# A change to a kernel

A Trainium2 kernel in raw Bass. Each change is traced through the code before it is run; then its result is given, and at the end why.

## The inputs

From the reference program:

~~~python
D_MODEL = 1024
BATCH = 1
SEQ = 256
DEPTH = 1
GRID_W = 64
CTX_LEN = 256
NORM_EPS = 1e-6
N_MOD = 6
NA_HEADS = 16
NA_HEAD_DIM = 64
NA_WIDTH = NA_HEADS * NA_HEAD_DIM
NA_KH = 8
NA_KW = 16
ROPE_BASE = 10000.0
SSD_WIDTH = 2 * D_MODEL
SSD_HEAD_DIM = 64
SSD_HEADS = SSD_WIDTH // SSD_HEAD_DIM
SSD_GROUPS = 4
SSD_STATE = 128
SSD_CONV = 5
SSD_CHUNK = 128
SSD_XBC = SSD_WIDTH + 2 * SSD_GROUPS * SSD_STATE
N_EXPERTS = 16
EXPERT_FF = 2048
EC_CAPACITY_FACTOR = 2
IN_COLS = 3 * NA_WIDTH + SSD_WIDTH + SSD_XBC + 2 * SSD_HEADS + 2 * D_MODEL
DEPTH_2 = 2
HEAD_DIM = 64
A_HEADS = 4
A_VDIM = 2 * HEAD_DIM
B_HEADS = 8
B_BRANCHES = ((128, 1), (512, 4), (2048, 16))
B_BLOCK = 128
C_HEADS = 16
C_Q_RANK = 384
C_KV_RANK = 256
C_NOPE = 64
C_ROPE = 32
C_VDIM = 64
C_SCALE = (C_NOPE + C_ROPE) ** -0.5
IDX_HEADS = 8
IDX_DIM = 64
IDX_ROPE = 32
TOPK_MAX = 256
Q_BLOCK = 128
D_FF = 4 * D_MODEL
PLE_DIM = 256
ROPE_THETA = 10000.0
EPS = 1e-6
N_EVEN = (DEPTH_2 + 1) // 2
F32 = jnp.float32
def setup_inputs(seed=0):
    out = dict(first_inputs(seed))
    for name, value in second_inputs(seed + 1).items():
        if name != "x":
            out[name + "_2"] = value
    return out
def setup_inputs(seed=0):
    import zlib
    import numpy as np
    out = dict(_drawn_inputs(seed))
    spreads = {}
    factors = {'norm_post_ffn': 3.268,
     'na_rpb': 7.136,
     'ssd_d_skip': 4.442,
     'g_cq_2': 2.743,
     'g_ckv_2': 5.435}
    for name, (base, spread) in spreads.items():
        noise = np.random.default_rng([zlib.crc32(name.encode()), seed]).standard_normal(out[name].shape)
        drawn = base * np.exp(spread * noise) if base else spread * noise
        out[name] = jnp.asarray(drawn.astype(out[name].dtype))
    for name, factor in factors.items():
        out[name] = (out[name] * factor).astype(out[name].dtype)
    return out
~~~

## The kernel

This version passes the check below. Parts that the changes do not touch are left out, as marked.

~~~python
from contextlib import ExitStack
import numpy as np
import concourse.bass as bass
from concourse import mybir
F32 = mybir.dt.float32
F32R = mybir.dt.float32r
ALU = mybir.AluOpType
ACT = mybir.ActivationFunctionType
AX = mybir.AxisListType
P = 128
L = 256
TT = L // P
# ... lines 13 to 17 left out
SLOTS = 4
SLOT = 4096
WORK = 29120
NA_HEADS, GRID_W, NA_KH, NA_KW = 16, 64, 8, 16
SSD_W, SSD_HEADS, SSD_G, SSD_N, CONV = 2048, 32, 4, 128, 5
# ... lines 23 to 26 left out
C_HEADS, CQ, CKV, CROPE, CNOPE = 16, 384, 256, 32, 64
IDX_HEADS, TOPK = 8, 64
C_SCALE = (CNOPE + CROPE) ** -0.5
DFF = 4096
# ... lines 31 to 46 left out
def constants():
# ... lines 48 to 72 left out
    ab = table(lambda d: tok, 32, 64, 64)
# ... lines 74 to 145 left out
def build(nc, d, out):
    es = ExitStack()
    with es:
        def sb(name, shape, dt=F32):
            return es.enter_context(nc.sbuf_tensor(name, shape, dt))
        def sem(name):
            return es.enter_context(nc.semaphore(name))
        next_byte = lambda: -(-nc.sbuf_base // 32) * 32
        ring_at = next_byte()
        ring = sb("ring", [P, SLOTS, SLOT])
        ring_parts = nc.alloc_sbuf_tensor_at("ring_parts", [P, SLOTS, SLOT], F32R, offset=ring_at)
# ... lines 157 to 181 left out
        bank = [es.enter_context(nc.psum_tensor(f"bank{i}", [P, 512], F32)) for i in range(8)]
# ... lines 183 to 195 left out
            def take(self, *dims):
                n = int(np.prod(dims))
                v = work[:, self.at:self.at + n]
                self.at += n
                assert self.at <= self.end, self.at
                if len(dims) == 1:
                    return v
                names = "abcde"[:len(dims)]
                return v.rearrange(f"p ({' '.join(names)}) -> p {' '.join(names)}", **dict(zip(names, dims)))
        consts_in = sem("consts_in")
        tables_in = sem("tables_in")
        x_in = sem("x_in")
        slot_full = [sem(f"slot_full{i}") for i in range(SLOTS)]
        chunk_used = sem("chunk_used")
        stage_end = sem("stage_end")
        eps_ready = sem("eps_ready")
        gemm_ready, gemm_freed = sem("gemm_ready"), sem("gemm_freed")
        rows_ready = sem("rows_ready")
        dve_step, act_step, pool_step = sem("dve_step"), sem("act_step"), sem("pool_step")
        grow_in, grow_loaded = sem("grow_in"), sem("grow_loaded")
        sT_ready, ada_ready, ada_copied, ada_cols, ada_done = (sem(n) for n in (
            "sT_ready", "ada_ready", "ada_copied", "ada_cols", "ada_done"))
        pads_ready, first_turned = sem("pads_ready"), sem("first_turned")
        gdiag_ready, grow_ready = sem("gdiag_ready"), sem("grow_ready")
        sq_done, std_done, xn_done, tr_ready = (sem(n) for n in ("sq_done", "std_done", "xn_done", "tr_ready"))
        post_std, x_done, norm_std, norm_done, turn_ready = (sem(n) for n in (
            "post_std", "x_done", "norm_std", "norm_done", "turn_ready"))
        raw_ready, swap_ready, swap_freed, rope_done = (sem(n) for n in (
            "raw_ready", "swap_ready", "swap_freed", "rope_done"))
        bias_in = [sem(f"bias_in{i}") for i in range(BIASES)]
        att_scores, att_biased, att_exp, att_probs, att_turned, att_copied, att_out, att_stored = (sem(n) for n in (
            "att_scores", "att_biased", "att_exp", "att_probs", "att_turned", "att_copied", "att_out", "att_stored"))
        counts = {}
        def stepper(eng, s):
            def link(ins):
                counts[id(s)] = counts.get(id(s), 0) + 1
                ins.then_inc(s, 1)
                eng.wait_ge(s, counts[id(s)])
# ... lines 234 to 241 left out
        GROUP, groups = {}, 0
# ... lines 243 to 249 left out
        CHUNK, chunks, NAME_OF = {}, [], {}
        used = [0]
        SPLIT = []
        def chunk(name, src, kt, n, released=None, split=False):
# ... lines 254 to 271 left out
        def token_chunks(name, w, c0, group_end):
            for u in range(2):
                chunk(f"{name}_{u}", rows_of(w, 512 * u, 512 * u + 512, c0, c0 + 512), 4, 512, (gemm_ready, group_end) if u else None, True)
        def narrow_chunk(name, c0, n, group_end):
            chunk(name, rows_of(d["w_in"], 0, D, c0, c0 + n), KT, n, (gemm_ready, group_end), True)
        for h in (0, 1):
            for i, t in enumerate("qkv"):
# ... lines 279 to 282 left out
                for n, _ in ADA_AFTER[f"{t}{h}"]:
# ... lines 284 to 310 left out
        FIRST_EXPERT = len(chunks)
        UPS, DOWNS = DFF // 256, DFF // 512
        chunks.extend([None] * (12 * NE))
        DOWN_ORDER = ([(i, h) for i in range(DOWNS - 2) for h in range(2)]
                      + [(i, h) for h in range(2) for i in (DOWNS - 2, DOWNS - 1)])
        def second_layer_chunks(l, w_o):
            rows_chunks(f"o{l}", w_o)
            for i in range(UPS):
                chunk(f"up{l}{i}", rows_of(d["w_mlp_in"][l], 0, D, 256 * i, 256 * i + 256), KT, 256,
                      (gemm_ready, GROUP[f"up{l}"] + 2 * i + 2), True)
# ... lines 321 to 330 left out
        for i, n in enumerate(("aq", "ak", "av", "bq", "bk", "bv")):
# ... lines 332 to 344 left out
        def slot(name):
            c = CHUNK[name]
            _, kt, n, _ = chunks[c]
            return ring[:, c % SLOTS, 0:kt * n].rearrange("p (t n) -> p t n", t=kt)
        hi_made, lo_made = sem("hi_made"), sem("lo_made")
        def halves_of(name, memory):
            c = CHUNK[name]
            _, kt, n, _ = chunks[c]
            return [memory[:, c % SLOTS, i * SLOT // 2:i * SLOT // 2 + kt * n] for i in range(2)]
        def split_upper(act, name):
# ... lines 355 to 364 stand in the diff
                split(eng, later)
        def split_chunk(pe, name):
            _, kt, n, _ = chunks[CHUNK[name]]
            pe.wait_ge(lo_made, SPLIT.index(name) + 1)
            lo, hi = (x.rearrange("p (t n) -> p t n", t=kt) for x in halves_of(name, ring_parts))
            return hi, lo
# ... lines 371 to 378 left out
        def wait_chunk(pe, name):
            c = CHUNK[name]
            pe.wait_ge(slot_full[c % SLOTS], slot_count(c))
        def feat_groups(pe, name, blocks, rows, t0, t1, first, n_groups):
            for i in range(n_groups):
                n, block = first + i, blocks + i
                w = split_chunk(pe, name if name in CHUNK else f"{name}_{block // 2}")
# ... lines 386 to 392 left out
        def token_groups(pe, name, rows, tiles, first):
            for u in range(2):
                w = split_chunk(pe, f"{name}_{u}")
# ... lines 396 to 406 left out
        def feat_groups_whole(pe, name, blocks, act, t0, t1, first, n_groups):
            w = slot(name)
            wait_chunk(pe, name)
            kt = chunks[CHUNK[name]][1]
            for i in range(n_groups):
# ... lines 412 to 414 left out
                for k in range(kt):
                    last = pe.matmul(bank[n % 4][:, 0:t1 - t0], w[:, k, (blocks + i) * P:(blocks + i + 1) * P],
                                     act[:, k, t0:t1], start=k == 0, stop=k == kt - 1)
                last.then_inc(gemm_ready, 1)
        def token_groups_whole(pe, name, act, tiles, width, first):
            w = slot(name)
            wait_chunk(pe, name)
            kt = chunks[CHUNK[name]][1]
            for i in tiles:
# ... lines 424 to 426 left out
                for k in range(kt):
                    last = pe.matmul(bank[n % 4][:, 0:width], act[:, k, i * P:(i + 1) * P], w[:, k, 0:width],
                                     start=k == 0, stop=k == kt - 1)
# ... lines 430 to 499 left out
        def norm_dve(dve, end, t):
# ... lines 501 to 503 left out
            dve.wait_ge(norm_std, 2 * NORMED.index(end) + t + 1)
            link(dve.reciprocal(small[:, c:c + 1], small[:, c - 1:c]))
            dve.tensor_scalar(xnm[:, t, :], xres[:, t, :], small[:, c:c + 1], None, ALU.mult).then_inc(norm_done, 1)
        def turn_tile(pe, end, t):
            if end in NORMED:
                pe.wait_ge(norm_done, 2 * NORMED.index(end) + t + 1)
# ... lines 510 to 517 left out
        def turned_tile(dve, end, t, mul=None, add=None, parts=False):
            link = stepper(dve, dve_step)
            for j in range(2):
# ... lines 521 to 525 left out
                elif add is None:
# ... lines 527 to 531 left out
                    for k in range(4):
                        i = 4 * j + k
                        dve.scalar_tensor_tensor(hn_lo[:, i, t * P:(t + 1) * P], src[:, k, :], mul[:, i:i + 1],
                                                 hn_hi[:, i, t * P:(t + 1) * P], ALU.mult, ALU.subtract)
                else:
                    for k in range(4):
                        i = 4 * j + k
                        ins = dve.tensor_scalar(dst[:, k, :], src[:, k, :], mul[:, i:i + 1], add[:, i:i + 1], ALU.mult, ALU.add)
                    if t == 0 and j == 1:
                        ins.then_inc(first_turned, 1)
# ... lines 542 to 549 left out
        def close_dve(dve, end, tmp, mul=None, add=None, parts=False, together=False):
            link = stepper(dve, dve_step)
            def residual(t):
                c = 36 + 8 * t
                dve.wait_ge(post_std, 2 * POSTED.index(end) + t + 1)
# ... lines 555 to 581 left out
        whole_made, upper_made = sem("whole_made"), sem("upper_made")
        mul1_ready = sem("mul1_ready")
        x_tiles = [x_early[:, t, :] for t in range(TT)] + [ctx_in[:, t, :] for t in range(TT)]
        def ada_act(act):
# ... lines 586 to 593 left out
            split_after(split_upper, act, "ada1")
# ... lines 595 to 602 left out
            split_after(split_upper, act, "ada2")
        def lower_rows(eng, k):
            eng.wait_ge(upper_made, 2 * k + 2)
# ... lines 606 to 612 stand in the diff
            wait_chunk(pe, f"ada{i}")
            w = slot(f"ada{i}")
            for k in range(KT):
# ... lines 616 to 629 left out
        def ada_dve(dve):
# ... lines 631 to 649 left out
            for k in range(KT):
# ... lines 651 to 653 left out
                for i, m in enumerate((mod, modc)):
# ... lines 655 to 689 left out
        def grow_out(copy, eng, i):
            for h in range(2):
                eng.wait_ge(grow_ready, 2 * i + h + 1)
                copy(grow[:, 512 * h:512 * h + 512], bank[4 + h][:, :]).then_inc(grow_in, 1)
# ... lines 694 to 697 left out
        def rope_act(act, group, extra=None):
# ... lines 699 to 707 left out
            act.copy(raw[:, n % 2, :], bank[group % 4][:, 0:L]).then_inc(gemm_freed, 1)
# ... lines 709 to 723 left out
        def rope_dve(dve, cos, sin, outs):
# ... lines 725 to 733 left out
            for i, (dst, p0, p1) in enumerate(outs):
                ins = dve.tensor_tensor(dst, rp[p0:p1, 0, :], rp[p0:p1, 1, :], ALU.add)
                if i < len(outs) - 1:
                    link(ins)
            ins.then_inc(rope_done, 1)
# ... lines 739 to 773 left out
        def att_dve(dve, A, after, lam_of=None, between={}):
# ... lines 775 to 810 left out
        def att_act(act, A, turned_free, between={}):
            n = A.units * A.parts
            for step in range(n + AHEAD):
# ... lines 814 to 823 left out
                if 0 <= i < n and i % A.parts == A.parts - 1:
# ... lines 825 to 828 left out
                    act.copy(A.turned(u), A.turned_bank(u)[:, 0:k * P].rearrange("p (k q) -> p k q", q=P)).then_inc(att_copied, 1)
# ... lines 830 to 865 left out
        zero_ready = sem("zero_ready")
        NA = []
        for hf in (0, 1):
# ... lines 869 to 877 left out
        def na_proj_pe(pe, hf):
            def ada_sets(t):
                for name, _ in ADA_AFTER[f"{t}{hf}"]:
# ... lines 881 to 887 left out
        def na_proj_act(act, hf):
            def ada_sets(t):
                for name, _ in ADA_AFTER[f"{t}{hf}"]:
                    n = GROUP[name]
                    act.wait_ge(gemm_ready, n + 1)
                    act.copy(ada_more[:, int(name[3:]) - ADA_FIRST, :], bank[n % 4][:, :]).then_inc(gemm_freed, 1)
            for b in range(4):
                rope_act(act, GROUP[f"q{hf}"] + b)
                if b % 2:
                    split_after(split_upper, act, f"q{hf}_{b // 2}")
            ada_sets("q")
            for b in range(4):
                g = GROUP[f"k{hf}"] + b
                rope_act(act, g, (kT[:, b, L:2 * L], bank[g % 4][:, L:2 * L]))
                if b % 2:
                    split_after(split_upper, act, f"k{hf}_{b // 2}")
            ada_sets("k")
            for i in range(4):
                g = GROUP[f"v{hf}"] + i
# ... lines 907 to 916 stand in the diff
            def split(name):
                return lambda act: split_upper(act, name)
            return {6 + 3 * i: split(name) for i, name in enumerate(next_splits(hf))}
        def na_proj_dve(dve, hf):
            link = stepper(dve, dve_step)
            if hf == 0:
# ... lines 923 to 930 stand in the diff
                pool.wait_ge(zero_ready, 1)
            for h in range(8 * hf + first, 8 * hf + last):
# ... lines 933 to 972 left out
        (dt_abs, dt_exp, dt_one, dt_ln, dt_ready, acs_ready, acs_done, at_ready, wct_done, at_done, negA_done, ctxw_done,
         sums_out) = (sem(n) for n in (
            "dt_abs", "dt_exp", "dt_one", "dt_ln", "dt_ready", "acs_ready", "acs_done", "at_ready", "wct_done", "at_done",
            "negA_done", "ctxw_done", "sums_out"))
        (pad_zero, conv_done, conv_silu, xt_ready, xt_done, xw_done, h0_ready, h0_done, yoff_ready, yoff_done, cb_ready,
         cb_done, seg_added, seg_exp, seg_done, y_ready, y_gated, y_sq, y_tot, y_std, y_norm) = (sem(n) for n in (
# ... lines 979 to 981 left out
        seg_added_b = sem("seg_added_b")
        abc_in = [sem(f"abc_in{i}") for i in range(2)]
# ... lines 984 to 998 left out
        def dt_sums(pe):
            pe.wait_ge(dt_ready, 1)
            F, B = slice(0, 32), slice(32, 64)
            def total(col, terms):
                for i, (m, tile, cols) in enumerate(terms):
# ... lines 1004 to 1070 left out
                c = 32 * dr + n
                eng.tensor_scalar(Em[:, n % EMS, c0:c1, :].rearrange("p c l -> p (c l)"), abc[:, n % 2, dr, l0:l0 + (c1 - c0) * P],
                                  nacs[:, s, c:c + 1], 0.0, ALU.add, ALU.min).then_inc(done, 1)
# ... lines 1074 to 1098 stand in the diff
                        pool.wait_ge(seg_added_b, 2 * n - 2)
# ... lines 1100 to 1106 stand in the diff
            nb = GB * g + blk
            o = bank[4 + blk % 2]
            if side == 0:
# ... lines 1110 to 1128 left out
        def ssd_pe(pe):
            dt_product(pe)
            for g in range(SSD_G + 1):
# ... lines 1132 to 1142 left out
                if g == SSD_G:
                    for i in range(GH, EARLY_GATES):
# ... lines 1145 to 1193 left out
        def ssd_act(act):
# ... lines 1195 to 1198 left out
            def take_block(g, b):
# ... lines 1200 to 1206 left out
                act.copy(cin[:, m % 2, 0:s, 2:L + 2], bank[n % 4][:, 0:s * L].rearrange("p (s l) -> p s l", s=s)).then_inc(gemm_freed, 1)
# ... lines 1208 to 1225 left out
            def take_gate(i):
                n = GROUP["gates"] + i
                act.wait_ge(gemm_ready, n + 1)
                act.copy(gT[:, i, :], bank[n % 4][:, 0:L]).then_inc(gemm_freed, 1)
# ... lines 1230 to 1233 left out
            for g in range(SSD_G + 1):
# ... lines 1235 to 1270 left out
                act.copy(bst, bank[6][:, 0:2 * P].rearrange("p (t n) -> p t n", t=TT)).then_inc(xt_done, 1)
                gate(2)
                for dr in range(2):
                    act.wait_ge(h0_ready, 2 * g + dr + 1)
                    act.copy(h0[:, dr, :], bank[6 + dr][:, :]).then_inc(h0_done, 1)
# ... lines 1276 to 1278 left out
        def ssd_dve(dve):
# ... lines 1280 to 1283 left out
            def convolve(g, b):
# ... lines 1285 to 1291 left out
                for k in range(1, CONV):
                    ins = dve.scalar_tensor_tensor(c, x[:, :, k:k + L], pc("conv_w", m * CONV + k), c, ALU.mult, ALU.add)
                    if k < CONV - 1:
                        link(ins)
                ins.then_inc(conv_done, 1)
# ... lines 1297 to 1312 left out
            for g in range(SSD_G + 1):
                for i in range(GH):
# ... lines 1315 to 1325 left out
                    if g == SSD_G and i in LAST_SPLITS:
                        if i == 0:
                            dve.wait_ge(lo_made, SPLIT.index("gates_1"))
# ... lines 1329 to 1335 left out
                if g < SSD_G:
                    for i in range(4):
# ... lines 1338 to 1346 left out
                        for dr in range(2):
                            h = slice(32 * dr + GH * g, 32 * dr + GH * g + GH)
                            if i < 2:
                                ins = dve.tensor_tensor(per_head(xdt[:, dr, i, :]), src, spread(dtv[:, i, h]), ALU.mult)
                                if dr == 0:
                                    link(ins)
                            else:
                                ins = dve.tensor_tensor(per_head(xw[:, dr, i - 2, :]), src, spread(wctx[:, i - 2, h]), ALU.mult)
                                ins.then_inc(xw_done, 1)
                        if i >= 2:
                            dve.wait_ge(xw_done, 4 * g + 2 * (i - 1))
                            ins = dve.drain()
                        ins.then_inc(xt_done, 1)
# ... lines 1360 to 1370 left out
                if g < SSD_G:
                    for i in range(2):
                        add_decays(dve, GH * g + i, 0, seg_added)
                    for t in range(TT):
                        dve.wait_ge(yoff_ready, 2 * g + t + 1)
                        for dr in range(2):
                            w = spread(eacs[:, t, 32 * dr + GH * g:32 * dr + GH * g + GH])
                            link(dve.tensor_tensor(per_head(yo2), per_head(bank[4 + 2 * t + dr][:, :]), w, ALU.mult))
                            ins = dve.tensor_tensor(yoff[:, t, :], yoff[:, t, :], yo2, ALU.add)
                            if dr == 0:
                                link(ins)
                        ins.then_inc(yoff_done, 1)
# ... lines 1383 to 1393 left out
        merged = sem("merged")
        o_rounded, o_made, y_rounded, y_made = sem("o_rounded"), sem("o_made"), sem("y_rounded"), sem("y_made")
# ... lines 1396 to 1405 left out
        def merge_pe(pe):
            feat_groups(pe, "gates", EARLY_GATES, hT, 0, L, GROUP["gates"] + EARLY_GATES, 16 - EARLY_GATES)
# ... lines 1408 to 1429 left out
            turn_tile(pe, MERGE, 0)
            pe.wait_ge(first_turned, 1)
# ... lines 1432 to 1442 stand in the diff
            act.activation(gT[:, 0:EARLY_GATES, :], gT[:, 0:EARLY_GATES, :], ACT.Sigmoid)
            for i in range(EARLY_GATES, 16):
# ... lines 1445 to 1447 left out
                if i % 2:
                    split_after(split_upper, act, f"gates_{i // 2}")
            act.dma_start(xres, d["x"].rearrange("(t p) n -> p t n", p=P)).then_inc(x_in, 16)
            for i in range(2):
                h = slice(8 * i, 8 * i + 8)
                act.copy(yT_hi[:, h, :], yT[:, h, :]).then_inc(y_rounded, 1)
            for name in MERGE_UNITS:
                split_upper(act, name)
# ... lines 1456 to 1474 stand in the diff
                dve.tensor_tensor(ut[:, i % 2, :], bank[n % 4][:, 0:L], gT[:, 8 + i, :], ALU.mult).then_inc(gemm_freed, 1)
                dve.wait_ge(gemm_freed, n + 1)
# ... lines 1477 to 1482 stand in the diff
        r5 = Region(AFTER_N + KT * L)
        tmp5 = r5.take(4, 512)
# ... lines 1485 to 1503 left out
        (logits_ready, aff_max, aff_exp, aff_done, affT_ready, place_ready, code_ready, pick_ready, gather_ready, gather_read,
         pgt_ready, pgt_done, pgate_done, zero_pg, xn_rounded, xn_split) = (sem(n) for n in (
             "logits_ready", "aff_max", "aff_exp", "aff_done", "affT_ready", "place_ready", "code_ready", "pick_ready",
             "gather_ready", "gather_read", "pgt_ready", "pgt_done", "pgate_done", "zero_pg", "xn_rounded", "xn_split"))
        (expert_used, gate_ready, up_ready, down_ready, xg_staged, pg_staged, gate_acted, hid_done, hid_turned, hid_copied,
         yo_done, scattered) = (sem(n) for n in (
             "expert_used", "gate_ready", "up_ready", "down_ready", "xg_staged", "pg_staged", "gate_acted", "hid_done",
             "hid_turned", "hid_copied", "yo_done", "scattered"))
        def route_act(act):
# ... lines 1513 to 1516 left out
            act.copy(xn_hi[:, :, :], xnm).then_inc(xn_rounded, 1)
            grow_out(act.copy, act, 1)
            for g in range(8):
                act.wait_ge(pgt_ready, g + 1)
                act.copy(PgT.rearrange("p e l -> p (e l)")[:, 512 * g:512 * g + 512], bank[4 + g % 2][:, :]).then_inc(pgt_done, 1)
# ... lines 1522 to 1549 left out
        def route_pool(pool):
            pool.memset(pg, 0.0)
            pool.wait_ge(xn_rounded, 1)
            pool.tensor_tensor(xn_lo[:, :, :], xnm, xn_hi[:, :, :], ALU.subtract).then_inc(xn_split, 1)
# ... lines 1554 to 1595 left out
        def expert_slot(k, kt):
            return ring[:, (FE + k) % SLOTS, :].rearrange("p (t n) -> p t n", t=kt)
# ... lines 1598 to 1646 left out
        def experts_act(act):
            act.sem_inc(gate_acted, 1)
            act.sem_inc(yo_done, 1)
            with act.Fori(0, NE // 2) as i:
                for e2 in range(2):
# ... lines 1652 to 1655 left out
                    act.copy(hidT[:, e2, :], bank[2][:, :]).then_inc(hid_copied, 1)
                    act.wait_ge(down_ready, e + 1)
                    act.copy(yo[:, e2, :], bank[3][:, :]).then_inc(yo_done, 1)
        def experts_dve(dve):
# ... lines 1660 to 1663 left out
            with dve.Fori(0, NE // 2) as i:
                for e2 in range(2):
# ... lines 1666 to 1670 left out
                        dve.tensor_scalar(pg[p0:p0 + 64, e2, half, :], PgT[p0:p0 + 64, bass.ds(e, 1), :].rearrange("p e l -> p (e l)"),
                                          1.0, None, ALU.mult).then_inc(pg_staged, 1)
                    dve.wait_ge(gate_acted, e + 2)
# ... lines 1674 to 1685 stand in the diff
        gterm = rm.take(2, 512)
        pT = rm.take(2, L)
        def mlp_pe(pe, l):
            rows = hn_hi, hn_lo
            for i in range(UPS):
                w = split_chunk(pe, f"up{l}{i}")
                for b in range(2):
                    n = GROUP[f"up{l}"] + 2 * i + b
# ... lines 1694 to 1698 left out
            hid = hid_hi, hid_lo
            def part(i, h, t):
                w = split_chunk(pe, f"dn{l}{i}{h}")
                for k in range(4):
                    last = product3(pe, bank[4 + 2 * t + h][:, :], [x[:, 4 * i + k, t * P:(t + 1) * P] for x in hid], [x[:, k, :] for x in w],
# ... lines 1704 to 1715 stand in the diff
                        turn_tile(pe, MLP + 3 * l, 0)
                    last = part(DOWNS - 2, h, t)
                    if t == 1:
# ... lines 1719 to 1721 left out
        def units_of(l):
            return [f"up{l}{i}" for i in range(UPS)] + [f"dn{l}{i}{h}" for i, h in DOWN_ORDER]
        SPLIT_EARLY = 2
# ... lines 1725 to 1773 stand in the diff
            w = slot(f"pp{l}")
            n = GROUP[f"ple{l}"]
            for t in range(TT):
# ... lines 1777 to 1827 left out
        qz_ab = {t: r6.take(4, 2, L) for t in "ab"}
        k_ab = {t: r6.take(4, L) for t in "ab"}
        v_ab = {t: r6.take(TT, 512) for t in "ab"}
# ... lines 1831 to 1836 left out
        lam_sum, lam_exp, av_ready, av_stored, sub_sum, sub_std, sub_done, sub_ready, sub_out = (sem(n) for n in (
# ... lines 1838 to 1845 left out
        def ab_proj_pe(pe):
            for t in "ab":
                for m in "qk":
                    roped_groups(pe, t + m, (hn_hi, hn_lo), L, "swap32", lambda: None)
                token_groups(pe, t + "v", (hn_hi, hn_lo), TT, GROUP[t + "v"])
# ... lines 1851 to 1862 stand in the diff
                for m in "qk":
                    for b in range(4):
                        rope_act(act, GROUP[t + m] + b)
                        if b % 2:
                            ab_split(split_upper, act, f"{t}{m}_{b // 2}")
                for i in range(TT):
                    n = GROUP[t + "v"] + i
                    act.wait_ge(gemm_ready, n + 1)
                    act.copy(v_ab[t][:, i, :], bank[n % 4][:, :]).then_inc(gemm_freed, 1)
                for u in range(2):
                    ab_split(split_upper, act, f"{t}v_{u}")
            act.wait_ge(lam_sum, 2)
# ... lines 1875 to 1889 stand in the diff
                                         op0=ALU.mult, op1=ALU.add, accum_out=lam[:, i:i + 1]).then_inc(lam_sum, 1)
            dve.wait_ge(lam_exp, 1)
            link(dve.tensor_tensor(lam[:, 4:5], lam[:, 2:3], lam[:, 3:4], ALU.subtract))
            link(dve.tensor_scalar(lam[:, 5:6], lam[:, 4:5], -1.0, -LAM_INIT, ALU.mult, ALU.add))
        def ab_att_pe(pe):
            def scores_a(pe, i, b):
                u, m = i // 2, i % 2
                h, qt = u // 2, u % 2
                return pe.matmul(b[:, 0:causal_w(u)], qz_ab["a"][:, h, m, qt * P:(qt + 1) * P], k_ab["a"][:, h, 0:causal_w(u)],
# ... lines 1899 to 1917 left out
            def scores_b(pe, u, b):
                h, qt = u // 2, u % 2
                return pe.matmul(b[:, 0:causal_w(u)], qz_ab["b"][:, h // 2, h % 2, qt * P:(qt + 1) * P], k_ab["b"][:, h // 2, 0:causal_w(u)],
# ... lines 1921 to 1982 left out
        q_rotated, sel_done = sem("q_rotated"), sem("sel_done")
        (c_std, c_norm, c_rot, ct_ready, ct_out, ix_ready, ix_relu, ix_added) = (sem(n) for n in (
# ... lines 1985 to 2036 left out
        def c_act(act):
            link = stepper(act, act_step)
            junk = acc.rearrange("p t l -> p (t l)")
            for i in range(4):
# ... lines 2041 to 2044 left out
                act.copy(cct[:, t, 512 * c:512 * c + w], bank[n % 4][:, 0:w]).then_inc(gemm_freed, 1)
# ... lines 2046 to 2053 left out
            for b in range(C_HEADS // 2):
# ... lines 2055 to 2057 left out
                act.copy(k_c[64:128, 2 * b + 1, :], bank[n % 4][64:128, 0:L]).then_inc(gemm_freed, 1)
            for n in range(2 * IDX_HEADS):
# ... lines 2060 to 2063 left out
                act.activation(relu[:, n % 2, 0:w], bank[4 + n % 2][:, 0:w], ACT.Relu).then_inc(ix_relu, 1)
            for i in range(4):
# ... lines 2066 to 2068 left out
                act.copy(v_c[:, t, 512 * h:512 * h + 512], bank[n % 4][:, :]).then_inc(gemm_freed, 1)
            for h in range(C_HEADS):
                n = GROUP["uq"] + h
                act.wait_ge(gemm_ready, n + 1)
                act.copy(q_c[:, h, :], bank[n % 4][:, 0:L]).then_inc(gemm_freed, 1)
# ... lines 2074 to 2081 left out
        def c_dve(dve):
            link = stepper(dve, dve_step)
            def turned_block(i):
                b = bank[6 + i % 2]
                dve.wait_ge(ct_ready, i + 1)
                if 2 <= i < 5:
                    ins = dve.tensor_scalar(cqT[:, i - 2, :], b[:, 0:L], pc("cq", i - 2), None, ALU.mult)
                elif i >= 5:
                    ins = dve.tensor_scalar(ckvT[:, i - 5, :], b[:, 0:L], pc("ckv", i - 5), None, ALU.mult)
                elif i == 0:
                    for odd in range(2):
                        p = slice(64 - 64 * odd, 128 - 64 * odd)
                        ins = dve.tensor_copy(k_c[p, odd:C_HEADS:2, :], b[p, 0:L].unsqueeze(1).broadcast_to([64, C_HEADS // 2, L]))
                        if not odd:
                            link(ins)
                else:
                    ins = dve.tensor_copy(kiT, b[:, 0:L])
                ins.then_inc(ct_out, 1)
# ... lines 2100 to 2152 left out
        out_in = sem("out_in")
# ... lines 2154 to 2156 left out
        def _(sp):
# ... lines 2158 to 2160 left out
            def load(c):
                src, kt, n, _ = chunks[c]
                if c >= SLOTS and chunks[c - SLOTS] is not None:
                    sp.wait_ge(*chunks[c - SLOTS][3])
# ... lines 2165 to 2184 left out
            def load_expert(e, first):
                for k, (src, kt) in enumerate(expert_sources(e)):
                    if k < 4:
                        sp.wait_ge(*(chunks[FE - SLOTS + k][3] if first else expert_left(8 + k, e - 1)))
# ... lines 2189 to 2191 left out
                    sp.dma_start(ring[:, s, :].rearrange("p (t n) -> p t n", t=kt), src).then_inc(slot_full[s], 16)
# ... lines 2193 to 2203 left out
        def _(pe):
# ... lines 2205 to 2235 left out
        def _(act):
# ... lines 2237 to 2251 left out
            for l in range(2):
                if l == 0:
                    split_upper(act, "aq_0")
# ... lines 2255 to 2258 left out
                    split_upper(act, "aq_1")
# ... lines 2260 to 2271 left out
        def _(dve):
# ... lines 2273 to 2303 left out
        @block.gpsimd
        def _(pool):
            ada_pool(pool)
# ... lines 2307 to 2332 stand in the diff
                    split_early_pool(pool, 0)
                    end_stage(pool, "pool")
                    pool.dma_start(tab[:, 0:3, :], d["tab"][:, 8:11, :]).then_inc(tab_in, 16)
                else:
                    load_grow(pool, 2)
                    c_pool(pool)
# ... lines 2339 to 2345 stand in the diff
def kernel(**inputs):
    import concourse.bacc as bacc
# ... lines 2348 to 2355 left out
~~~

## The check

Each version is built for the chip and then run in the instruction-level simulator with its race detector on. The run must end, and the outputs must be finite and agree with the reference within bounds. A version can fail by a data race, a semaphore race, a deadlock, NaN or inf, wrong values, a read of memory that it has not written, or a refusal by the build. The simulator fills memory that was never written with NaN and refuses most reads of bytes that still belong to an earlier tile.

## Change 1, to the kernel above

~~~diff
--- before.py
+++ after.py
@@ -355,10 +355,19 @@
             c = CHUNK[name]
             act.wait_ge(slot_full[c % SLOTS], slot_count(c))
             act.copy(halves_of(name, ring_parts)[1], halves_of(name, ring)[0]).then_inc(hi_made, 1)
-        def split_lower(pool, name):
+        def split_lower(dve, name):
             lo, hi = halves_of(name, ring_parts)
+            dve.wait_ge(hi_made, SPLIT.index(name) + 1)
+            dve.tensor_tensor(lo, halves_of(name, ring)[0], hi, ALU.subtract).then_inc(lo_made, 1)
+        PIECE = 512
+        def split_lower_pool(pool, name):
+            lo, hi = halves_of(name, ring_parts)
+            whole = halves_of(name, ring)[0]
+            _, kt, n, _ = chunks[CHUNK[name]]
             pool.wait_ge(hi_made, SPLIT.index(name) + 1)
-            pool.tensor_tensor(lo, halves_of(name, ring)[0], hi, ALU.subtract).then_inc(lo_made, 1)
+            for c in range(0, kt * n, PIECE):
+                ins = pool.tensor_tensor(lo[:, c:c + PIECE], whole[:, c:c + PIECE], hi[:, c:c + PIECE], ALU.subtract)
+            ins.then_inc(lo_made, 1)
         def split_after(split, eng, name):
             later = NAME_OF.get(CHUNK[name] + 3)
             if later in SPLIT:
@@ -606,7 +615,7 @@
             eng.wait_ge(whole_made, 2 * k + 2)
             eng.tensor_tensor(hT_lo[:, k, :], h_whole[:, k, :], hT_hi[:, k, :], ALU.subtract)
         def ada_pool(pool):
-            split_after(split_lower, pool, "ada1")
+            split_after(split_lower_pool, pool, "ada1")
             for k in range(0, KT, 2):
                 lower_rows(pool, k)
         def ada_set(pe, i, b):
@@ -907,10 +916,6 @@
                 act.wait_ge(gemm_ready, g + 1)
                 act.copy(v_na[:, i, :], bank[g % 4][:, :]).then_inc(gemm_freed, 1)
             ada_sets("v")
-        def na_proj_pool(pool, hf):
-            for t in "qk":
-                for u in range(2):
-                    split_after(split_lower, pool, f"{t}{hf}_{u}")
         def next_splits(hf):
             return [n for n in (NAME_OF[CHUNK[f"v{hf}_0"] + i] for i in range(3, 7)) if n in SPLIT]
         def na_splits_act(hf):
@@ -923,8 +928,12 @@
                 link(dve.memset(qz, 0.0))
             for b in range(4):
                 rope_dve(dve, tb("na_qc"), tb("na_qs"), [(qz[0:64, b, 0, :], 0, 64), (qz[64:128, b, 1, :], 64, 128)])
+                if b % 2:
+                    split_after(split_lower, dve, f"q{hf}_{b // 2}")
             for b in range(4):
                 rope_dve(dve, tb("na_kc"), tb("na_ks"), [(kT[:, b, 0:L], 0, 128)])
+                if b % 2:
+                    split_after(split_lower, dve, f"k{hf}_{b // 2}")
         def na_bias_pool(pool, hf, first, last):
             if hf == 0 and first == 0:
                 pool.memset(na_bias, 0.0).then_inc(zero_ready, 1)
@@ -1074,25 +1083,25 @@
         SPLIT_AT = {4: "xs{}_0", 6: "xs{}_1"}
         EARLY_GATES = 12
         def ssd_pool(pool):
-            split_after(split_lower, pool, "dt")
-            split_after(split_lower, pool, "xs0_0")
+            split_after(split_lower_pool, pool, "dt")
+            split_after(split_lower_pool, pool, "xs0_0")
             pool.wait_ge(at_done, 1)
             pool.dma_start(sums.rearrange("d h l -> (d h) l"), AT[0:64, :]).then_inc(sums_out, 16)
             pool.wait_ge(sums_out, 16)
             for n in range(SSD_HEADS + 2):
                 if n == 2:
                     for name in ("xs0_1", "b0", "c0"):
-                        split_after(split_lower, pool, name)
+                        split_after(split_lower_pool, pool, name)
                 if n >= 2:
                     add_decays(pool, n - 2, 1, seg_added_b)
                     g, i = divmod(n - 2, GH)
                     if i == 0 and 0 < g:
-                        split_after(split_lower, pool, f"b{g}")
-                        split_after(split_lower, pool, f"c{g}")
+                        split_after(split_lower_pool, pool, f"b{g}")
+                        split_after(split_lower_pool, pool, f"c{g}")
                     if i in (1, 2) and g + 1 < SSD_G:
-                        split_after(split_lower, pool, f"z{g}_{i - 1}")
+                        split_after(split_lower_pool, pool, f"z{g}_{i - 1}")
                     elif i in SPLIT_AT and g + 1 < SSD_G:
-                        split_after(split_lower, pool, SPLIT_AT[i].format(g + 1))
+                        split_after(split_lower_pool, pool, SPLIT_AT[i].format(g + 1))
                 if n < SSD_HEADS:
                     if n >= 2:
                         pool.wait_ge(seg_added, 2 * n - 2)
@@ -1100,7 +1109,7 @@
                     pool.dma_start(abc[:, n % 2], sums[:, n, :].partition_broadcast(P)).then_inc(abc_in[n % 2], 16)
             pool.wait_ge(lo_made, SPLIT.index("gates_5"))
             for u in range(2, EARLY_GATES // 2 - 1):
-                split_after(split_lower, pool, f"gates_{u}")
+                split_after(split_lower_pool, pool, f"gates_{u}")
         def product(pe, g, r):
             n = GH * g + r
             blk, side = r // 2, r % 2
@@ -1432,11 +1441,6 @@
             logits(pe, 0)
             turn_tile(pe, MERGE, 1)
         MERGE_UNITS = [n for n in SPLIT if n.startswith(("na_", "ssd_", "out"))][3:]
-        def merge_pool(pool):
-            for u in range(EARLY_GATES // 2 - 1, 8):
-                split_after(split_lower, pool, f"gates_{u}")
-            for name in MERGE_UNITS:
-                split_lower(pool, name)
         def merge_act(act):
             act.copy(oT_hi[:, :, :], oT).then_inc(o_rounded, 1)
             split_after(split_upper, act, f"gates_{EARLY_GATES // 2 - 1}")
@@ -1456,19 +1460,27 @@
             close_act(act, MERGE, rows_ready, [ROWS["out"] + j + 1 for j in range(4)], tmp4)
         def merge_dve(dve):
             link = stepper(dve, dve_step)
+            merge_splits = iter(MERGE_UNITS)
+            def split_next():
+                split_lower(dve, next(merge_splits))
             grow_dve_in(dve, 0, gdiag4)
+            split_after(split_lower, dve, f"gates_{EARLY_GATES // 2 - 1}")
             dve.wait_ge(o_rounded, 1)
             dve.tensor_tensor(oT_lo[:, :, :], oT, oT_hi[:, :, :], ALU.subtract).then_inc(o_made, 1)
+            split_after(split_lower, dve, "gates_6")
             for i in range(2):
                 h = slice(8 * i, 8 * i + 8)
                 dve.wait_ge(y_rounded, i + 1)
                 dve.tensor_tensor(yT_lo[:, h, :], yT[:, h, :], yT_hi[:, h, :], ALU.subtract).then_inc(y_made, 1)
             grow_out(dve.tensor_copy, dve, 0)
+            split_after(split_lower, dve, "gates_7")
             dve.wait_ge(gemm_freed, GROUP["na"])
             for i in range(8):
                 n = GROUP["na"] + i
                 dve.wait_ge(gemm_ready, n + 1)
                 dve.tensor_tensor(uT[:, i, :], bank[n % 4][:, 0:L], gT[:, i, :], ALU.mult).then_inc(gemm_freed, 1)
+                if i % 2:
+                    split_next()
             for i in range(8):
                 n = GROUP["ssd"] + i
                 dve.wait_ge(gemm_ready, n + 1)
@@ -1477,6 +1489,11 @@
                 link(dve.tensor_tensor(uT[:, i, :], uT[:, i, :], ut[:, i % 2, :], ALU.add))
                 link(dve.tensor_copy(uT_hi[:, i, :], uT[:, i, :]))
                 dve.tensor_tensor(uT_lo[:, i, :], uT[:, i, :], uT_hi[:, i, :], ALU.subtract).then_inc(merged, 1)
+                if i % 2:
+                    split_next()
+                    split_next()
+            for name in merge_splits:
+                split_lower(dve, name)
             dve.wait_ge(merged, 8)
             dve.wait_ge(x_in, 48)
             close_dve(dve, MERGE, tmp4, mul2, mod[:, 24:32])
@@ -1674,12 +1691,12 @@
                     dve.wait_ge(up_ready, e + 1)
                     dve.tensor_tensor(hid[:, e2, :], bank[1][:, :], sg[:, e2, :], ALU.mult).then_inc(hid_done, 1)
         tab_in, pT_in = sem("tab_in"), sem("pT_in")
-        hid_squared, hid_rounded, hid_made = sem("hid_squared"), sem("hid_rounded"), sem("hid_made")
+        hid_relu, hid_squared, hid_rounded = sem("hid_relu"), sem("hid_squared"), sem("hid_rounded")
         HID = AFTER_N + KT * L
         hid_hi = parts_in_work("hid_hi", [P, DFF // P, L], HID)
         hid_lo = parts_in_work("hid_lo", [P, DFF // P, L], HID + DFF // P * L)
         rm = Region(HID + 2 * DFF // P * L)
-        hid_r, hid_sq = rm.take(2, L), rm.take(2, L)
+        hid_r = rm.take(2, L)
         tmpm = xnm.rearrange("p t (h n) -> p (t h) n", h=2)
         rm = Region(AFTER_N)
         gs = rm.take(TT, D)
@@ -1704,12 +1721,12 @@
                                     i == 0 and k == 0, i == DOWNS - 1 and k == 3)
                 return last
             for i in range(DOWNS - 2):
-                pe.wait_ge(hid_made, 32 * l + 4 * i + 4)
+                pe.wait_ge(gemm_freed, GROUP[f"up{l}"] + 4 * i + 4)
                 for h in range(2):
                     for t in range(TT):
                         last = part(i, h, t)
                     last.then_inc(chunk_used, 1)
-            pe.wait_ge(hid_made, 32 * l + 32)
+            pe.wait_ge(gemm_freed, GROUP[f"up{l}"] + 2 * UPS)
             for t in range(TT):
                 for h in range(2):
                     if t == 1 and h == 1:
@@ -1725,49 +1742,50 @@
         def mlp_act(act, l):
             units = units_of(l)
             split_upper(act, units[SPLIT_EARLY])
+            def round_hid(m):
+                n = GROUP[f"up{l}"] + m
+                act.wait_ge(hid_squared, 32 * l + m + 1)
+                act.copy(hid_hi[:, m, :], bank[n % 4][:, 0:L]).then_inc(hid_rounded, 1)
             for i in range(UPS):
-                split_upper(act, units[i + SPLIT_EARLY + 1])
-                for b in range(2):
-                    m = 2 * i + b
+                for m in (2 * i, 2 * i + 1):
                     n = GROUP[f"up{l}"] + m
                     act.wait_ge(gemm_ready, n + 1)
                     if m >= 2:
                         act.wait_ge(hid_squared, 32 * l + m - 1)
-                    act.activation(hid_r[:, m % 2, :], bank[n % 4][:, 0:L], ACT.Relu).then_inc(gemm_freed, 1)
+                    act.activation(hid_r[:, m % 2, :], bank[n % 4][:, 0:L], ACT.Relu).then_inc(hid_relu, 1)
                     if m >= 1:
-                        act.wait_ge(hid_squared, 32 * l + m)
-                        act.copy(hid_hi[:, m - 1, :], hid_sq[:, (m - 1) % 2, :]).then_inc(hid_rounded, 1)
-            act.wait_ge(hid_squared, 32 * l + 32)
-            act.copy(hid_hi[:, 31, :], hid_sq[:, 1, :]).then_inc(hid_rounded, 1)
+                        round_hid(m - 1)
+                split_upper(act, units[i + SPLIT_EARLY + 1])
+            round_hid(2 * UPS - 1)
             for u in units[UPS + SPLIT_EARLY + 1:]:
                 split_upper(act, u)
             close_act(act, MLP + 3 * l, rows_ready, [ROWS[f"dn{l}"] + j + 1 for j in range(4)], tmpm)
         def mlp_dve(dve, l):
-            for m in range(33):
-                if m < 32:
-                    dve.wait_ge(gemm_freed, GROUP[f"up{l}"] + m + 1)
-                    if m >= 2:
-                        dve.wait_ge(hid_made, 32 * l + m - 1)
-                    dve.tensor_tensor(hid_sq[:, m % 2, :], hid_r[:, m % 2, :], hid_r[:, m % 2, :], ALU.mult).then_inc(hid_squared, 1)
-                if m >= 1:
-                    dve.wait_ge(hid_rounded, 32 * l + m)
-                    dve.wait_ge(hid_squared, 32 * l + m)
-                    dve.tensor_tensor(hid_lo[:, m - 1, :], hid_sq[:, (m - 1) % 2, :], hid_hi[:, m - 1, :], ALU.subtract).then_inc(hid_made, 1)
-            last = units_of(l)[-2:]
-            dve.wait_ge(lo_made, SPLIT.index(last[0]))
-            for u in last:
+            units = units_of(l)
+            split_lower(dve, units[SPLIT_EARLY])
+            def lower_hid(m):
+                n = GROUP[f"up{l}"] + m
+                dve.wait_ge(hid_rounded, 32 * l + m + 1)
+                dve.tensor_tensor(hid_lo[:, m, :], bank[n % 4][:, 0:L], hid_hi[:, m, :], ALU.subtract).then_inc(gemm_freed, 1)
+            for i in range(UPS):
+                for m in (2 * i, 2 * i + 1):
+                    b = bank[(GROUP[f"up{l}"] + m) % 4][:, 0:L]
+                    dve.wait_ge(hid_relu, 32 * l + m + 1)
+                    dve.tensor_tensor(b, b, hid_r[:, m % 2, :], ALU.mult).then_inc(hid_squared, 1)
+                    if m >= 1:
+                        lower_hid(m - 1)
+                split_lower(dve, units[i + SPLIT_EARLY + 1])
+            lower_hid(2 * UPS - 1)
+            for u in units[UPS + SPLIT_EARLY + 1:]:
                 split_lower(dve, u)
             dve.wait_ge(grow_loaded, 16 * (2 * l + 2))
             close_dve(dve, MLP + 3 * l, tmpm)
-        def mlp_pool(pool, l):
-            for u in units_of(l)[SPLIT_EARLY:-2]:
-                split_lower(pool, u)
         def split_early_act(act, l):
             for u in units_of(l)[:SPLIT_EARLY]:
                 split_upper(act, u)
         def split_early_pool(pool, l):
             for u in units_of(l)[:SPLIT_EARLY]:
-                split_lower(pool, u)
+                split_lower_pool(pool, u)
         def load_grow(pool, i):
             pool.dma_start(grow[:, :], d["g_post"][i:i + 1, :].partition_broadcast(P).rearrange("q o n -> q (o n)")).then_inc(grow_loaded, 16)
         def ple_pe(pe, l):
@@ -1851,12 +1869,10 @@
         def ab_split(split, eng, name):
             if CHUNK[name] + 3 <= CHUNK["bv_1"]:
                 split_after(split, eng, name)
+        qz_zero = sem("qz_zero")
         def ab_proj_pool(pool):
-            split_lower(pool, "ak_0")
             for t in "ab":
-                for m in "qkv":
-                    for u in range(2):
-                        ab_split(split_lower, pool, f"{t}{m}_{u}")
+                pool.memset(qz_ab[t], 0.0).then_inc(qz_zero, 1)
         def ab_proj_act(act):
             split_upper(act, "ak_0")
             for t in "ab":
@@ -1875,15 +1891,21 @@
             act.activation(lam[:, 2:4], lam[:, 0:2], ACT.Exp).then_inc(lam_exp, 1)
         def ab_proj_dve(dve):
             link = stepper(dve, dve_step)
-            link(dve.memset(qz_ab["a"], 0.0))
-            link(dve.memset(qz_ab["b"], 0.0))
+            split_lower(dve, "ak_0")
             dve.wait_ge(tab_in, 16)
-            for t in "ab":
+            for i, t in enumerate("ab"):
+                dve.wait_ge(qz_zero, i + 1)
                 for b in range(4):
                     q = qz_ab[t]
                     rope_dve(dve, tb("ab_qc"), tb("ab_qs"), [(q[0:64, b, 0, :], 0, 64), (q[64:128, b, 1, :], 64, 128)])
+                    if b % 2:
+                        ab_split(split_lower, dve, f"{t}q_{b // 2}")
                 for b in range(4):
                     rope_dve(dve, tb("ab_kc"), tb("ab_ks"), [(k_ab[t][:, b, :], 0, 128)])
+                    if b % 2:
+                        ab_split(split_lower, dve, f"{t}k_{b // 2}")
+                for u in range(2):
+                    ab_split(split_lower, dve, f"{t}v_{u}")
             hv = heads[:, 128:SKIP0].rearrange("p (i d) -> p i d", i=4)
             for i in range(2):
                 dve.tensor_tensor_reduce(out=oA[:, i, 0:HD], in0=hv[:, 2 * i, :], in1=hv[:, 2 * i + 1, :], scale=1.0, scalar=0.0,
@@ -2307,26 +2329,24 @@
             end_stage(pool, "pool")
             for hf in range(2):
                 if hf == 0:
-                    split_after(split_lower, pool, "ada2")
-                na_proj_pool(pool, hf)
+                    split_after(split_lower_pool, pool, "ada2")
                 na_bias_pool(pool, hf, 0, BIASES)
                 end_stage(pool, "pool")
                 na_bias_pool(pool, hf, BIASES, 8)
                 for name in next_splits(hf):
-                    split_lower(pool, name)
+                    split_lower_pool(pool, name)
                 end_stage(pool, "pool")
             ssd_pool(pool)
             end_stage(pool, "pool")
-            merge_pool(pool)
             end_stage(pool, "pool")
             pool.dma_start(tab, d["tab"][:, 4:8, :]).then_inc(tab_in, 16)
             route_pool(pool)
             end_stage(pool, "pool")
             for l in range(2):
                 if l == 0:
-                    split_lower(pool, "aq_0")
+                    split_lower_pool(pool, "aq_0")
                     end_stage(pool, "pool")
-                    split_lower(pool, "aq_1")
+                    split_lower_pool(pool, "aq_1")
                     load_grow(pool, 0)
                     ab_proj_pool(pool)
                     end_stage(pool, "pool")
@@ -2339,7 +2359,6 @@
                     split_early_pool(pool, 1)
                     end_stage(pool, "pool")
                 load_grow(pool, 2 * l + 1)
-                mlp_pool(pool, l)
                 end_stage(pool, "pool")
                 ple_pool(pool, l)
                 end_stage(pool, "pool")
~~~

### Trace

1. The diff in order.
 - `split_lower` now names DVE. The new `split_lower_pool` cuts the subtract into 512-column pieces and only the last piece increments `lo_made`.
 - `ada_pool`, the SSD sites, `next_splits`, `aq_0`, `aq_1`, `ada2` and the early splits use the pool form.
 - `na_proj_pool` is removed; its splits go into `na_proj_dve`.
 - `merge_pool` is removed; its splits go into `merge_dve` through an iterator.
 - MLP: `hid_sq` and `hid_made` go, `hid_relu` comes. The square is written in place in `bank[n % 4]`, and `gemm_freed` is now incremented by DVE. PE waits on `gemm_freed`. `mlp_pool` is removed.
 - `ab_proj_pool` now only clears `qz_ab` and increments `qz_zero`. The splits, `ak_0` included, move to `ab_proj_dve`.

2. Pieces. `halves_of` gives `kt * n` columns. With KT = 8, q or up units are 8*256 = 2048, four pieces. A 128-column unit gives 1024, two pieces. A 64-column unit gives 512, one piece. Each piece writes `lo` over the same bytes as its own `whole` slice, so no piece touches another. Each Q7 core takes its share of the instructions in turn, and the Trainium skill says an instruction completes only when all eight cores have signalled. The last piece's increment therefore covers the earlier ones.

3. MLP, first trips. Act at m=0: `act.wait_ge(gemm_ready, n + 1)`, relu into `hid_r[0]`, `hid_relu` = 1. DVE: `dve.wait_ge(hid_relu, 32 * l + m + 1)`, then b times `hid_r`, `hid_squared` = 1. Act at m=1 does relu, then `round_hid(0)` after `hid_squared` ≥ 1. DVE at m=1 multiplies, then `lower_hid(0)` waits for `hid_rounded` ≥ 1 and frees the bank. At m=2 act writes `hid_r[0]` after `hid_squared` ≥ 1, which is the square of m=0. At m=31 the trailing `round_hid(31)` and `lower_hid(31)` close the chain. x times relu(x) equals relu(x) squared.

4. MLP operands. DVE writes PSUM in fp32 and has one PSUM input and one SBUF input per instruction, which is legal. The accesses to one bank run PE, act, DVE, act, DVE, each behind a semaphore, so no bank collision arises. PE's `gemm_freed` wait for `4 * i + 4` covers `hid_lo` through m = 4i+3, and `hid_hi` through the DVE wait on `hid_rounded`.

5. MLP splits. Act and DVE both make units[2] first, then units[i+3] after pair i. units[i+3] takes the slot of units[i-1], which PE left at `gemm_ready` GROUP+2i. At i=15 this is units[18], in the slot of up 14. The tail needs the slots of up 15 and of earlier down units, and PE's down parts need only `lower_hid(31)`, issued before the tail. No cycle.

6. Merge. 2048 columns per split unit give 4 na, 8 ssd and 4 out units, so `[3:]` leaves 13. The `split_next` calls number 4 in the na loop (i = 1, 3, 5, 7) and 8 in the ssd loop, 12 in all; the last unit goes to the trailing loop. na_3 is made after i=1 and needed at i=6. The first three ssd units exist before the ssd loop, and two more follow each odd i, before PE needs them. The slot of each was released by then, since DVE has already waited for the later `gemm_ready`. Act's `split_upper` calls there do not wait on DVE in the printed lines. No deadlock is seen.

7. Now `lo_made`, which is one count with two incrementing engines. PE waits `pe.wait_ge(lo_made, SPLIT.index(name) + 1)`, so the k-th increment must be the k-th unit's. The earlier code guards handovers: `dve.wait_ge(lo_made, SPLIT.index("gates_1"))`, `pool.wait_ge(lo_made, SPLIT.index("gates_5"))`, and the removed `dve.wait_ge(lo_made, SPLIT.index(last[0]))`. The new `split_lower` waits only on `hi_made`, which act increments. The question is which handovers are ordered by something else.

8. MLP handover: units[0:2] on pool come before an `end_stage`, and DVE starts after it. Pool's `gates_*` splits end before the stage end that precedes merge. `next_splits` are followed by `end_stage` before the next half's DVE splits. The waits inside `end_stage` are left out; taken as the barrier its use shows, these close.

9. First half: pool runs `split_after(split_lower_pool, pool, "ada2")` in the stage where DVE runs the split after `q0_0` at b=1. Does rope b=1 imply that pool's unit is finished? That holds if PE takes the `lo_made` wait of the next q chunk before the swap of block 1. The order inside `roped_groups` is left out, so this handover stays open.

10. The `aq_1` handover. Pool after `end_stage`:
 `split_lower_pool(pool, "aq_1")`, then `load_grow(pool, 0)`, then `ab_proj_pool(pool)`.
 DVE in the same stage, as the first work of `ab_proj_dve`: `split_lower(dve, "ak_0")`, before even `dve.wait_ge(tab_in, 16)`.
 The hi side: act does `split_upper(act, "aq_1")`, then `split_upper(act, "ak_0")` at the head of `ab_proj_act`. Let SPLIT.index("aq_1") = k; ak_0 is k+1. Pool waits `hi_made` ≥ k+1; DVE waits `hi_made` ≥ k+2. Neither waits on the other.

11. Times by hand for 2048 columns of fp32. Act's copy is about 1.9 µs. Pool starts at the head of this stage, T, and by the Trainium skill's GPSIMD page two-input work runs at about half DVE's rate (4497 against 2293 ns at 2048), plus extra dispatch for four pieces: end after T+4.5 µs. DVE starts at about T+1.9 µs and ends at about T+4.2 µs. DVE's increment can come first. Then `lo_made` reaches k+1 through `ak_0`, and PE's wait for `aq_1` passes while pool still writes `lo` of `aq_1`.

12. Could another line order them? `qz_zero` is incremented by pool after aq_1, but DVE waits for it only after issuing ak_0: `dve.wait_ge(qz_zero, i + 1)` stands below. PE's first waits are for aq_0 and aq_1, neither of which DVE waits for before ak_0. The DVE lines ahead of `ab_proj_dve` are left out; the diff adds none there, and formerly both splits sat on pool in program order. Nothing printed orders the two increments.

13. Remaining places: `qz_ab` is cleared by pool under `qz_zero` before rope writes it, so that closes. `hid_sq` leaves space, and no buffer grows.

14. Ranking: the unordered increments of `lo_made` by pool (aq_1) and DVE (ak_0) are there on every schedule as a missing order, and the times make the swap likely. The q0 handover of step 9 would be the same kind, earlier. The late `lo` bytes would be a data race that follows from the wrong wait. The forecast is a semaphore race on `lo_made`.

Verdict before the run: it fails with a semaphore race (chance of passing: 10 in 100).

### Result

The version failed with a semaphore race.

~~~text
SemaphoreRace: PE (I-4980) waits for semaphore $154 lo_made >= 63, which can be met by Pool (I-14913) (incremented it to 63) and also by DVE (I-12765) (incremented it to 64): on hardware the wait may pass after either.
~~~

## Trying a fix

Step 10 found it: PE's wait for 63 belongs to `aq_1`, whose increment comes from Pool (I-14913), while DVE (I-12765) adds 64 for `ak_0`, unordered with it. The shared `split_lower` must wait for all earlier units, which also covers the open handover of step 9.

~~~diff
--- before.py
+++ after.py
@@ -358,4 +358,5 @@
         def split_lower(dve, name):
             lo, hi = halves_of(name, ring_parts)
+            dve.wait_ge(lo_made, SPLIT.index(name))
             dve.wait_ge(hi_made, SPLIT.index(name) + 1)
             dve.tensor_tensor(lo, halves_of(name, ring)[0], hi, ALU.subtract).then_inc(lo_made, 1)
~~~

At `ak_0` DVE now waits for 63, so its increment to 64 follows Pool's. Each later DVE split waits for a count its predecessors supply. Pool's `aq_1` needs only act's `hi_made`, so no cycle shows there. The guard would deadlock if a left-out split ran out of `SPLIT` order, which PE's counts would already forbid. The remaining risk is a hidden fault after this point, in the MLP or the left-out stages. Chance of passing: 80 in 100.

The patched version passed the check.

The pass confirms that ordering DVE's splits behind all earlier units cures the fault; the patched version was not run on a chip. "must wait for all earlier units" holds for `ak_0`, but the guard need not stand in `split_lower`: one wait before `split_lower(dve, "ak_0")` would order the named pair. The patch thus adds more order than the named pair needs.

## Why change 1 failed

For a wait for at least a count on a semaphore whose increments all add 1, as here, an increment that it did not count is safe only when it is ordered after the wait or after the increments that the wait counted. Before the change one engine's program order supplied the second.

Results on a chip could be wrong: the Trainium skill's architecture page says engines run in parallel and synchronise only through semaphores, so PE could read unfinished `lo` data (not run).

The trace in hindsight. The trace's forecast was right, and steps 10 and 12, which decided it, hold. Step 11's end times leave out the SBUF interface that the two engines share: a DVE instruction with two SBUF inputs and a Pool instruction that reads SBUF block each other for a whole instruction. The times are therefore not firm, but the race rests on the missing order and not on them. Step 5 is wrong that PE's down parts need only `lower_hid(31)`: `part` also waits for each unit's `lo_made` through `split_chunk`. Its finding of no cycle stands, since the patched version keeps that order and passes.

Step 8 closed the MLP handover on `end_stage`, whose lines are left out, and step 9 left the one from `ada2` to the q0 split open. The patched version waits at both, so its pass does not show whether either could race without the wait.

To carry over. When work that increments one shared counting semaphore is moved from one engine to another, check at every handover that the later unit's increment is ordered after the other engine's earlier ones, or after the waits that count those. An order after a different semaphore that feeds both engines is not enough.
